# A change to a kernel

A Trainium2 kernel in raw Bass. Each change is traced through the code before it is run; then its result is given, and at the end why.

## The inputs

From the reference program:

~~~python
D_MODEL = 1024
BATCH = 1
SEQ = 256
DEPTH = 1
HEAD_DIM = 64
DIL_GROUPS = ((128, 1), (512, 4), (2048, 16))
N_DIL_GROUPS = 3
DIL_HEADS = 4
MOBA_HEADS = 8
MOBA_BLOCK = 256
MOBA_TOPK = 3
MOBA_Q_CHUNK = 16
N_SELF_HEADS = N_DIL_GROUPS * DIL_HEADS + MOBA_HEADS
REL_BUCKETS = 32
REL_MAX_DIST = 2048
N_MEM = 256
CROSS_HEADS = 4
CROSS_HEAD_DIM = 128
PEER_HEADS = 8
PEER_N_KEYS = 128
PEER_N_EXPERTS = PEER_N_KEYS * PEER_N_KEYS
PEER_KEY_DIM = 256
PEER_TOPK = 16
PEER_TOKEN_CHUNK = 128
RMS_EPS = 1e-6
NEG_INF = -1e30
DIL_WIDTH = N_DIL_GROUPS * 3 * DIL_HEADS * HEAD_DIM
MOBA_WIDTH = 3 * MOBA_HEADS * HEAD_DIM
GATE_WIDTH = 2 * D_MODEL
IN_COLS = DIL_WIDTH + MOBA_WIDTH + GATE_WIDTH
kernel_name = 'hybrid_dilated_moba_peer_layer'
_drawn_inputs = setup_inputs
def setup_inputs(seed: int = 0) -> dict:
    key = jax.random.key(seed)
    ks = jax.random.split(key, 20)
    f32 = jnp.float32
    D = D_MODEL
    def nrm(k, shape, scale):
        return jax.random.normal(k, shape, f32) * scale
    def gain(k, shape):
        return 1.0 + 0.05 * jax.random.normal(k, shape, f32)
    wa = DIL_HEADS * HEAD_DIM
    wb = MOBA_HEADS * HEAD_DIM
    wc = CROSS_HEADS * CROSS_HEAD_DIM
    return {
        'x': nrm(ks[0], (BATCH, SEQ, D), 1.0),
        'mem': nrm(ks[1], (BATCH, N_MEM, D), 1.0),
        'rel_bias': nrm(ks[2], (REL_BUCKETS, N_SELF_HEADS), 0.5),
        'g_mix': gain(ks[3], (DEPTH, D)),
        'w_in': nrm(ks[4], (DEPTH, D, IN_COLS), D ** -0.5),
        'b_gate': nrm(ks[5], (DEPTH, GATE_WIDTH), 0.02),
        'w_branch_a': nrm(ks[6], (DEPTH, wa, D), wa ** -0.5),
        'w_branch_b': nrm(ks[7], (DEPTH, wb, D), wb ** -0.5),
        'w_out': nrm(ks[8], (DEPTH, D, D), D ** -0.5),
        'g_cross': gain(ks[9], (DEPTH, D)),
        'g_mem': gain(ks[10], (DEPTH, D)),
        'w_q_cross': nrm(ks[11], (DEPTH, D, wc), D ** -0.5),
        'w_kv_cross': nrm(ks[12], (DEPTH, D, 2 * wc), D ** -0.5),
        'w_o_cross': nrm(ks[13], (DEPTH, wc, D), wc ** -0.5),
        'g_ffn': gain(ks[14], (DEPTH, D)),
        'w_q_peer': nrm(ks[15], (DEPTH, D, PEER_HEADS * PEER_KEY_DIM), D ** -0.5),
        'peer_sub_keys': nrm(ks[16], (DEPTH, 2, PEER_N_KEYS, PEER_KEY_DIM // 2), (PEER_KEY_DIM // 2) ** -0.5),
        'peer_u': nrm(ks[17], (DEPTH, PEER_N_EXPERTS, D), D ** -0.5),
        'peer_v': nrm(ks[18], (DEPTH, PEER_N_EXPERTS, D), 0.5),
        'g_final': gain(ks[19], (D,)),
    }
def setup_inputs(seed=0):
    import zlib
    import numpy as np
    out = dict(_drawn_inputs(seed))
    spreads = {}
    factors = {'b_gate': 5.849, 'g_cross': 2.932}
    for name, (base, spread) in spreads.items():
        noise = np.random.default_rng([zlib.crc32(name.encode()), seed]).standard_normal(out[name].shape)
        drawn = base * np.exp(spread * noise) if base else spread * noise
        out[name] = jnp.asarray(drawn.astype(out[name].dtype))
    for name, factor in factors.items():
        out[name] = (out[name] * factor).astype(out[name].dtype)
    return out
~~~

## The kernel

This version passes the check below. Parts that the changes do not touch are left out, as marked.

~~~python
from contextlib import ExitStack
import numpy as np
import concourse.bass as bass
from concourse import mybir
ALU = mybir.AluOpType
ACT = mybir.ActivationFunctionType
AX = mybir.AxisListType
F32 = mybir.dt.float32
F32R = mybir.dt.float32r
U32 = mybir.dt.uint32
P = 128
D = 1024
S = 256
TILES = S // P
CHUNKS = D // P
HEAD_DIM = 64
DIL_HEADS, DIL_GROUPS = 4, 3
MOBA_HEADS = 8
SELF_HEADS = DIL_HEADS * DIL_GROUPS + MOBA_HEADS
SOFTMAXES = DIL_HEADS + MOBA_HEADS
CROSS_HEADS, CROSS_DIM = 4, 128
PEER_HEADS, PEER_KEYS, TOPK = 8, 128, 16
EPS = 1e-6
MASKED = -1e30
# ... lines 25 to 31 stand in the diff
PANELS = ([f"qkv{j}" for j in range(15)] + [f"gate{j}" for j in range(8)]
          + ["branch_a", "branch_b0", "branch_b1", "kv0", "kv1"] + [f"out{j}" for j in range(4)] + ["kv2", "kv3"]
          + [f"qcross{j}" for j in range(2)] + [f"ocross{j}" for j in range(2)]
          + [f"qpeer{j}" for j in range(PEER_HEADS)])
RAW_RING = 2
SPLIT_RING = 3
RING = 8
GROUP = 2
DIAGS = 4
UNITS = TILES * PEER_HEADS
# ... lines 42 to 48 stand in the diff
QUERIES_FIRST = 3
SPLIT_AT_SLOT = 5
SPLIT_AFTER_GELU = 1
QUERY_AFTER_GROUP = 3
SCORES_AFTER_GROUP = 5
LAST_SPLIT = PANELS.index("qpeer2")
OWN_PLACE = SPLIT_RING
# ... lines 56 to 65 stand in the diff
    for n in range(ALL_FROM + TOPK):
        b = JOINS[n] if n in JOINS else waiting.pop(0)
        waiting.append(b)
        buffers.append(b)
# ... lines 70 to 73 left out
PLACE_OF = {"ocross1": OWN_PLACE, "qpeer0": PANELS.index("qcross0") % SPLIT_RING,
# ... lines 75 to 78 left out
    if PANELS[n] in PLACE_OF:
# ... lines 80 to 85 left out
    before = PANEL_BEFORE.get(name, PANELS[n - SPLIT_RING if n < LAST_SPLIT else n - 1])
# ... lines 87 to 96 left out
GATE_AFTER_TURN = {1: 2, 3: 3, 5: 4, 7: 5, 9: 6, 11: 7}
def product_order():
    order = []
    def add(name, engine):
# ... lines 101 to 110 stand in the diff
        if r in GATE_AFTER_SCORES:
            add(f"gate{GATE_AFTER_SCORES[r]}", "act")
    for r in range(SOFTMAXES + 1):
        if r < SOFTMAXES:
            for s in self_slots(r):
                add(f"probs_t{s}", ("act", "dve")[s % 2])
# ... lines 117 to 146 left out
        for half in range(2):
# ... lines 148 to 168 left out
def taken_count(name):
    return sum(1 for other, _ in PRODUCTS[:PLACE[name] + 1] if TAKER[other] == TAKER[name])
# ... lines 171 to 176 left out
def build(nc, x_in, mem_in, rel_bias, panels, keys_in, experts, gain_cols, gain_rows, ident_in,
          onehot_in, mask_in, iota_in, out):
    with ExitStack() as ctx:
        def sb(name, shape, dt=F32):
            return ctx.enter_context(nc.sbuf_tensor(name, shape, dt))
        def sem(name):
            return ctx.enter_context(nc.semaphore(name))
        line_dram = nc.dram_tensor("line_scratch", [LINE_COPIES, SELF_HEADS, LINE_PAD], F32)
        x = sb("x", [P, TILES, D])
        raw = sb("raw", [P, RAW_RING, PANEL])
# ... lines 187 to 194 left out
        ident = sb("ident", [P, P])
        gains = sb("gains", [P, 48])
        half_b = sb("half_b", [P, 16])
        iota = sb("iota", [P, PAIRS])
        keysT = sb("keysT", [P, 2, PEER_KEYS])
# ... lines 200 to 213 left out
        spare = sb("spare", [P, 1])
# ... lines 215 to 217 left out
        key_rest = sb("key_rest", [P, 2, PEER_KEYS])
        ranked = sb("ranked", [P, 2, 2, TOPK])
        ranked_i = sb("ranked_i", [P, 2, TOPK], U32)
        pairs = sb("pairs", [P, 2, PAIRS])
        pairs_rest = sb("pairs_rest", [P, PAIRS])
        top = sb("top", [P, TOPK])
        top_at = sb("top_at", [P, TOPK], U32)
        top_atf = sb("top_atf", [P, TOPK])
        expert_f = sb("expert_f", [P, TOPK])
        expert = sb("expert", [P, AHEAD, TOPK], U32)
        neg_top = sb("neg_top", [P, 1])
# ... lines 229 to 256 left out
        line = part(18944, LINE_PAD)
        line_mask = part(19328, LINE_PAD)
        onehot = part(19712, LINE_PAD)
        rel_sb = part(20096, SELF_HEADS)
        keys_rows = part(20160, 2, PEER_KEYS)
        mem_rows = part(20480, TILES, D)
        qcT = part(0, CROSS_HEADS, S)
        c_probs = part(1024, CROSS_HEADS, TILES * S)
        c_probsT = part(3072, 2, TILES * S)
        cross_xn = part(5120, TILES, D)
        ckT = part(9216, CROSS_HEADS, S)
        cV = part(10240, TILES, CROSS_HEADS * CROSS_DIM)
        pick = work[:].rearrange("p (k c) -> p k c", k=TOPK)
        ring = part(0, RING, 2 * D)
# ... lines 271 to 277 stand in the diff
        def at_buffer(b):
            return ring[:, b, :] if b < RING else late_ring[:, LATE[b - RING], :]
        def buffer_of(u, s):
            first = isinstance(u, int) and u < QUERY_UNITS
            return BUFFER_OF_SLOT[u * TOPK + s if first else ALL_FROM + s]
        def slot(u, s):
            return at_buffer(buffer_of(u, s))
        last_squares = slot(UNITS - 1, 0)[:, 0:D]
        gained = slot(UNITS - 1, 1)[:, 0:512]
        def landed_count(u, s):
# ... lines 288 to 290 left out
            before = BUFFER_OF_SLOT[:ALL_FROM].count(BUFFER_OF_SLOT[ALL_FROM + s])
            return u * 16 + 16 * (before - QUERY_UNITS + 1)
        def query_rows(h, t):
            return qpT[:, h % 2, :, (1 - t) * P:(2 - t) * P]
        def split_parts(n):
            place = split_place(n)
# ... lines 297 to 306 stand in the diff
        panel_in = [sem(f"panel_in{i}") for i in range(RAW_RING)]
        early_in = {name: sem(f"early_in_{name}") for name in LOADED_EARLY}
        w_hi_ready = sem("w_hi_ready")
        w_lo_ready = sem("w_lo_ready")
# ... lines 311 to 315 left out
        product_ready = sem("product_ready")
        taken = {"act": sem("taken_act"), "dve": sem("taken_dve")}
# ... lines 318 to 342 left out
        h_rows_ready = sem("h_rows_ready")
        route_step = sem("route_step")
        top_ready = sem("top_ready")
# ... lines 346 to 351 stand in the diff
        acts_ready = sem("acts_ready")
        diag_ready = sem("diag_ready")
        final_ready = sem("final_ready")
# ... lines 355 to 369 left out
        SMALL = 5
# ... lines 371 to 376 left out
        def wait_apart(eng, semaphore, value):
            eng.wait_ge(semaphore, value)
            eng.nop(nofuse=True)
        block = ctx.enter_context(nc.Block())
# ... lines 381 to 389 stand in the diff
            sp.dma_start(gains[:], gain_cols).then_inc(first_in, 16)
            load_panel(0)
            load_panel(1)
            sp.dma_start(iota[:], iota_in).then_inc(small_in, 16)
            sp.dma_start(rel_sb[0:rel_bias.shape[0]], rel_bias).then_inc(small_in, 16)
# ... lines 395 to 409 stand in the diff
                if name == "qkv2":
                    sp.wait_ge(taken["dve"], taken_count("line"))
                    sp.dma_start(line_dram.ap().rearrange("q h c -> h q c"),
                                 line[0:SELF_HEADS].unsqueeze(1).to_broadcast([SELF_HEADS, LINE_COPIES, LINE_PAD])
                                 ).then_inc(line_out, 16)
                if name in BIAS_AFTER:
                    a = BIAS_AFTER.index(name)
                    if a == 0:
                        sp.wait_ge(line_out, 16)
# ... lines 419 to 422 left out
                if name == "qcross0":
                    sp.wait_ge(merged_ready, CHUNKS // 2)
                    sp.dma_start(g_ffn_row, gain_rows[0:1].to_broadcast([P, D])).then_inc(rows_in, 16)
            sp.wait_ge(w_lo_ready, PANELS.index("qpeer4") + 1)
            sp.dma_start(g_final_row, gain_rows[1:2].to_broadcast([P, D])).then_inc(final_row_in, 16)
            for n, (t, half) in enumerate(((0, 0), (0, 1), (1, 1))):
                sp.wait_ge(final_ready, n + 1)
                cols = slice(half * 512, (half + 1) * 512)
                sp.dma_start(out[0, t * P:(t + 1) * P, cols], x[:, t, cols]).then_inc(out_done, 16)
            sp.wait_ge(out_done, 16 * 2 * TILES)
        @block.tensor
        def _(pe):
            def begin(name):
                n = PLACE[name]
                if n >= BANKS:
                    before = PRODUCTS[n - BANKS][0]
                    pe.wait_ge(taken[TAKER[before]], taken_count(before))
                return bank(name)
# ... lines 441 to 450 left out
            def turn(stage, xn):
                pe.wait_ge(xn_ready, NORM[stage] + 1)
                for c in range(4):
                    b = begin(f"turn_{stage}{c}")
                    for k in range(2):
                        for t in range(TILES):
                            mm = pe.transpose(b[:, k * S + t * P:k * S + (t + 1) * P],
                                              xn[:, t, (2 * c + k) * P:(2 * c + k + 1) * P], ident[:])
                    mm.then_inc(product_ready, 1)
            def channels_by_tokens(name, acts_t, stage=None):
                w = panel(name)
                b = begin(name)
                for blk in range(2):
                    for k in range(CHUNKS):
# ... lines 465 to 467 left out
                        mm = split_product(b[:, blk * S:(blk + 1) * S], cut(w, slice(None), slice(at, at + P)),
                                           cut(acts_t, slice(None), k, slice(None)), k == 0, k == CHUNKS - 1)
                mm.then_inc(product_ready, 1)
            def tokens_by_channels(name, acts_t):
                w = panel(name)
                b = begin(name)
                for t in range(TILES):
                    for k in range(CHUNKS):
                        mm = split_product(b[:, t * S:(t + 1) * S],
                                           cut(acts_t, slice(None), k, slice(t * P, (t + 1) * P)),
                                           cut(w, slice(None), slice(k * S, (k + 1) * S)), k == 0, k == CHUNKS - 1)
                mm.then_inc(product_ready, 1)
            def all_taken(name):
                for e in ("act", "dve"):
                    count = sum(1 for other, _ in PRODUCTS[:PLACE[name] + 1] if TAKER[other] == e)
                    if count:
                        pe.wait_ge(taken[e], count)
            h_pair = (h_hi, h_lo)
# ... lines 486 to 505 stand in the diff
                    b = begin(f"score{s}")
                    lo = HEAD_DIM * (head % 2)
                    q = qT[lo:lo + HEAD_DIM, head // 2, :]
                    k = kT[lo:lo + HEAD_DIM, head // 2, :]
                    pe.matmul(b[:, 0:P], q[:, 0:P], k[:, 0:P], start=True, stop=True)
                    pe.matmul(b[:, P:3 * P], q[:, P:S], k, start=True, stop=True).then_inc(product_ready, 1)
                if r in GATE_AFTER_SCORES:
                    channels_by_tokens(f"gate{GATE_AFTER_SCORES[r]}", h_pair)
            for r in range(SOFTMAXES + 1):
                if r < SOFTMAXES:
                    pe.wait_ge(probs_ready, r + 1)
                    for s in self_slots(r):
                        b = begin(f"probs_t{s}")
                        for i in range(3):
                            mm = pe.transpose(b[:, i * P:(i + 1) * P], probs[:, s, i * P:(i + 1) * P], ident[:])
                        mm.then_inc(product_ready, 1)
                if r in GATE_AFTER_TURN:
                    channels_by_tokens(f"gate{GATE_AFTER_TURN[r]}", h_pair)
                if r >= 1:
# ... lines 525 to 528 left out
                    for i, head in enumerate(heads):
# ... lines 530 to 532 left out
                        mm = pe.matmul(b[lo:lo + HEAD_DIM, P:S], v[:, 1, :], pt[:, S:3 * P],
                                       start=False, stop=(i == len(heads) - 1))
                    mm.then_inc(product_ready, 1)
            turn("mem", mem_rows)
            all_taken(f"self_o{SOFTMAXES - 1}")
            for branch, first_chunk, chunks in (("A", 0, 2), ("B", 2, 4)):
                for c in range(4):
# ... lines 540 to 542 left out
                    for i in range(2):
                        col = (2 * c + i) * P % width
                        for k in range(chunks):
                            at = k * width + col
                            mm = split_product(b[:, i * S:(i + 1) * S], cut(w, slice(None), slice(at, at + P)),
# ... lines 548 to 563 left out
            for n in range(CROSS_HEADS):
                b = begin(f"cross_score{n}")
                for t in range(TILES):
                    mm = pe.matmul(b[:, t * S:(t + 1) * S], qcT[:, n, t * P:(t + 1) * P], ckT[:, n, :],
# ... lines 568 to 575 left out
            for n in range(CROSS_HEADS + 1):
                if n < CROSS_HEADS:
                    b = begin(f"cross_probs_t{n}")
                    pe.wait_ge(c_probs_ready, n + 1)
                    for m in range(TILES):
                        for t in range(TILES):
                            mm = pe.transpose(b[:, m * S + t * P:m * S + (t + 1) * P],
                                              c_probs[:, n, t * S + m * P:t * S + (m + 1) * P], ident[:])
                    mm.then_inc(product_ready, 1)
                if n >= 1:
                    b = begin(f"cross_o{n - 1}")
                    all_taken(f"cross_probs_t{n - 1}")
                    for m in range(TILES):
                        mm = pe.matmul(b[:, 0:S], cV[:, m, (n - 1) * P:n * P],
# ... lines 590 to 593 left out
            def cross_output(t):
                for j in range(2):
                    w_high, w_low = panel(f"ocross{j}")
                    dst = y[:, t, j * 512:(j + 1) * 512]
                    for k in range(CROSS_HEADS):
# ... lines 599 to 602 left out
                        mm = pe.matmul(dst, o_low, w_high[:, cols], start=False, stop=False, skip_group_check=True)
                    mm.then_inc(product_ready, 1)
            def turn_rows(t):
                for half in range(2):
                    b = begin(f"turn{t}_{half}")
                    pe.wait_ge(taken["dve"], taken_count(f"ocross{half}_{t}"))
                    for i in range(4):
                        c = 4 * half + i
                        mm = pe.transpose(b[:, i * P:(i + 1) * P], h_rows[:, t, c * P:(c + 1) * P], ident[:])
                    mm.then_inc(product_ready, 1)
            def query(h, t):
                w = panel(f"qpeer{h}")
                b = begin(f"qpeer{h}_{t}")
                for k in range(CHUNKS):
                    if k % 4 == 0:
                        all_taken(f"turn{t}_{k // 4}")
                    mm = split_product(b[:, 0:S], cut(h_pair, slice(None), k, slice(t * P, (t + 1) * P)),
# ... lines 620 to 623 left out
                for p in range(2):
                    mm = pe.transpose(b[:, p * P:(p + 1) * P], query_rows(h, t)[:, p, :], ident[:])
# ... lines 626 to 628 left out
                for p in range(2):
                    mm = pe.matmul(b[:, p * P:(p + 1) * P], qpT[:, h % 2, p, t * P:(t + 1) * P], keysT[:, p, :],
                                   start=True, stop=True)
                mm.then_inc(product_ready, 1)
            def use_group(u, t, g):
                pe.wait_ge(diag_ready, u * (TOPK // GROUP) + (g + 1))
                for s in range(g * GROUP, (g + 1) * GROUP):
                    row = slot(u, s)
                    for half in range(2):
                        at = D + half * 512
                        mm = pe.matmul(y[:, t, half * 512:(half + 1) * 512], diag[:, s % DIAGS, :],
# ... lines 640 to 642 left out
            def key_score(h):
                b = begin(f"key_score{h}")
                all_taken(f"qpeer{h}")
                for t in range(TILES):
                    for p in range(2):
                        mm = pe.matmul(b[:, (2 * t + p) * P:(2 * t + p + 1) * P],
# ... lines 649 to 677 left out
            for s in range(SINGLES_FROM, TOPK):
                pe.wait_ge(last_diag, s - SINGLES_FROM + 1)
                row = slot(UNITS - 1, s)
                for half in range(2):
                    at = D + half * 512
                    mm = pe.matmul(y[:, 1, half * 512:(half + 1) * 512], diag[:, s % DIAGS, :],
                                   row[:, at:at + 512], start=False, stop=False, skip_group_check=True)
                    if s == TOPK - 1 and half == 0:
                        mm.then_inc(first_half_summed, 1)
                mm.then_inc(slot_free, 1)
        @block.scalar
        def _(act):
            split = [0]
            def split_panel(n):
# ... lines 692 to 698 stand in the diff
                split[0] += 1
            def pace(name):
                while split[0] <= min(PANELS.index(name) + 2, len(PANELS) - 1):
                    split_panel(split[0])
            def take(name):
                act.wait_ge(product_ready, PLACE[name] + 1)
                return bank(name)
            def took(instruction):
                instruction.then_inc(taken["act"], 1)
# ... lines 708 to 714 left out
            def roots(stage):
                n = NORM[stage]
                act.wait_ge(meansq_ready, n + 1)
                nc.scalar.activation(root[:, n, :], meansq[:, n, :], ACT.Sqrt).then_inc(root_ready, 1)
            def load_sqrt_table():
                nc.scalar.activation(spare[:, 0:1], row_sum[:, 0, 0:1], ACT.Sqrt)
            def turned(stage, dst, gain):
                for c in range(4):
                    b = take(f"turn_{stage}{c}")
                    for k in range(2):
# ... lines 725 to 745 stand in the diff
                b = take(f"gate{j}")
                for k in range(2):
                    at = 2 * j + k
                    i = nc.scalar.activation(gate_pair(j)[:, k, :], b[:, k * S:(k + 1) * S], ACT.Tanh,
                                             bias=half_b[:, at:at + 1], scale=0.5)
                took(i)
# ... lines 752 to 761 left out
            for r in range(SOFTMAXES + 1):
# ... lines 763 to 769 left out
                if r >= 1:
                    b = take(f"self_o{r - 1}")
                    self_o_high(nc.scalar.copy, r - 1, b, o_hi).then_inc(high_ready, 1)
# ... lines 773 to 935 left out
        def _(dve):
            def take(name):
                dve.wait_ge(product_ready, PLACE[name] + 1)
                return bank(name)
            def took(instruction):
                instruction.then_inc(taken["dve"], 1)
            split = [0]
            def split_panel(n):
                dve.wait_ge(w_hi_ready, n + 1)
                high, low = split_parts(n)
                nc.vector.tensor_tensor(low, raw_panel(n), high.bitcast(F32), ALU.subtract).then_inc(w_lo_ready, 1)
# ... lines 947 to 964 left out
            def turned(stage, hi, lo, gain):
                for c in range(4):
                    b = take(f"turn_{stage}{c}")
                    dve.wait_ge(high_ready, high_count(f"turn_{stage}{c}"))
                    for k in range(2):
                        n = 2 * c + k
                        i = nc.vector.scalar_tensor_tensor(lo[:, n, :], b[:, k * S:(k + 1) * S],
                                                           gains[:, gain + n:gain + n + 1],
                                                           hi[:, n, :].bitcast(F32), ALU.mult, ALU.subtract)
                    took(i)
            normalise("mix", x, mix_xn)
            dve.wait_ge(first_in, 32)
# ... lines 977 to 989 stand in the diff
                nc.vector.reciprocal(row_inv[:, r, :], row_sum[:, r, :]).then_inc(row_inv_ready, 1)
            dve.wait_ge(bias_in, 16 * (P // LINE_COPIES))
            for r in range(SOFTMAXES):
                s0, n = self_slots(r)[0], len(self_slots(r))
                for s, head in zip(self_slots(r), self_softmax_heads(r)):
                    b = take(f"score{s}")
                    nc.vector.scalar_tensor_tensor(probs[:, s, 0:P], b[:, 0:P], HEAD_DIM ** -0.5,
                                                   bias[:, head, P:S], ALU.mult, ALU.add)
                    took(nc.vector.scalar_tensor_tensor(probs[:, s, P:3 * P], b[:, P:3 * P], HEAD_DIM ** -0.5,
                                                        bias[:, head, :], ALU.mult, ALU.add))
                dve.wait_ge(taken["dve"], taken_count(f"score{s}"))
# ... lines 1001 to 1059 left out
            for h in range(CROSS_HEADS + 2):
# ... lines 1061 to 1068 left out
                if 1 <= h <= CROSS_HEADS:
                    b = take(f"cross_probs_t{h - 1}")
                    if h >= 3:
                        dve.wait_ge(product_ready, PLACE[f"cross_o{h - 3}"] + 1)
                    took(nc.vector.tensor_copy(c_probsT[:, (h - 1) % 2, :], b))
                if h >= 2:
                    b = take(f"cross_o{h - 2}")
                    dve.wait_ge(high_ready, high_count(f"cross_o{h - 2}"))
# ... lines 1077 to 1083 left out
            def turned_rows(t):
                for half in range(2):
                    b = take(f"turn{t}_{half}")
                    dve.wait_ge(high_ready, high_count(f"turn{t}_{half}"))
# ... lines 1088 to 1095 left out
            def rows_rstd(t):
                dve.wait_ge(ffn_root_ready, t + 1)
                nc.vector.reciprocal(rstd[:, FFN, t:t + 1], root[:, FFN, t:t + 1]).then_inc(ffn_rstd_ready, 1)
            split_panel(PANELS.index("qpeer0"))
            dve.wait_ge(rows_in, 16)
# ... lines 1101 to 1108 stand in the diff
            def route_step_of(u, k):
                if k == 0:
                    if isinstance(u, int) and u < PEER_HEADS:
                        dve.wait_ge(taken["act"], taken_count(f"key_score{u}_0" if u < QUERIES_FIRST
                                                              else f"key_score{u}"))
                    nc.vector.tensor_copy(key_cur[:].rearrange("p a b -> p (a b)"),
                                          scores[:, bass.ds(u * 2 * PEER_KEYS, 2 * PEER_KEYS)]
                                          ).then_inc(route_step, 1)
                elif k == 1:
                    after_step(u, 1)
                    nc.vector.max(ranked[:, 0, 0, 0:8], key_cur[:, 0, :])
                    nc.vector.max(ranked[:, 0, 1, 0:8], key_cur[:, 1, :]).then_inc(route_step, 1)
                elif k == 2:
                    after_step(u, 2)
                    nc.vector.match_replace(key_rest[:, 0, :], ranked[:, 0, 0, 0:8], key_cur[:, 0, :], -3e38)
                    nc.vector.match_replace(key_rest[:, 1, :], ranked[:, 0, 1, 0:8], key_cur[:, 1, :], -3e38
                                            ).then_inc(route_step, 1)
                elif k == 3:
                    after_step(u, 3)
                    nc.vector.max(ranked[:, 0, 0, 8:16], key_rest[:, 0, :])
                    nc.vector.max(ranked[:, 0, 1, 8:16], key_rest[:, 1, :]).then_inc(route_step, 1)
                elif k == 4:
# ... lines 1131 to 1134 left out
                    nc.vector.max_index(ranked_i[:, 1, 8:16], ranked[:, 0, 1, 8:16], key_rest[:, 1, :]
                                        ).then_inc(route_step, 1)
# ... lines 1137 to 1153 left out
                elif k == 8:
                    after_step(u, 8)
                    nc.vector.match_replace(pairs_rest[:], top[:, 0:8], pairs[:, 0, :], -3e38).then_inc(route_step, 1)
                elif k == 9:
                    after_step(u, 9)
                    nc.vector.max(top[:, 8:16], pairs_rest[:])
                    nc.vector.tensor_scalar(neg_top[:], top[:, 0:1], -1.0, None, ALU.mult).then_inc(route_step, 1)
                elif k == 10:
                    after_step(u, 10)
                    nc.vector.max_index(top_at[:, 0:8], top[:, 0:8], pairs[:, 0, :])
                    nc.vector.max_index(top_at[:, 8:16], top[:, 8:16], pairs_rest[:]).then_inc(top_ready, 1)
                elif k == 11:
                    wait_apart(dve, top_ready, u + 1)
                    nc.vector.tensor_copy(top_atf[:], top_at[:]).then_inc(route_step, 1)
                elif k == 12:
                    after_step(u, 11)
                    nc.vector.tensor_tensor(pick[:], top_atf[:].unsqueeze(2).to_broadcast([P, TOPK, PAIRS]),
                                            iota[:].unsqueeze(1).to_broadcast([P, TOPK, PAIRS]), ALU.is_equal
                                            ).then_inc(route_step, 1)
                elif k == 13:
                    after_step(u, 12)
                    nc.vector.tensor_tensor(pick[:], pick[:],
                                            pairs[:, 1, :].unsqueeze(1).to_broadcast([P, TOPK, PAIRS]), ALU.mult
                                            ).then_inc(route_step, 1)
                elif k == 14:
                    after_step(u, 13)
                    nc.vector.tensor_reduce(expert_f[:], pick[:], AX.X, ALU.add).then_inc(route_step, 1)
                elif k == 15:
                    after_step(u, 14)
                    flat = expert[:].rearrange("p a b -> p (a b)")
                    nc.vector.tensor_copy(flat[:, bass.ds((u % AHEAD) * TOPK, TOPK)], expert_f[:]
                                          ).then_inc(experts_ready, 1)
# ... lines 1186 to 1191 stand in the diff
                if not isinstance(u, int) or u:
                    nc.vector.tensor_copy(gate_now, gate_next)
                nc.vector.reciprocal(top_inv[:], top_sum[:]).then_inc(gate_step, 1)
                dve.wait_ge(gate_step, u * 2 + 1)
                nc.vector.tensor_scalar(gate_next, top_exp[:], top_inv[:, 0:1], None, ALU.mult
# ... lines 1197 to 1216 left out
            def last_weight_diag(s):
                dve.wait_ge(last_act, s - SINGLES_FROM + 1)
                dve.wait_ge(slot_free, (UNITS - 1) * TOPK + s - DIAGS + 1)
                nc.vector.tensor_scalar(diag[:, s % DIAGS, :], ident[:], acts[:, s:s + 1], gate_now[:, s:s + 1],
                                        ALU.mult, ALU.mult).then_inc(last_diag, 1)
            def use_unit(u, t, late_query=None, routed=True):
                for s in range(TOPK):
# ... lines 1224 to 1226 left out
                    if s == SPLIT_AT_SLOT and late_query is not None:
                        split_panel(PANELS.index(f"qpeer{late_query}"))
                    if isinstance(u, int) and u == 0 and s == 1:
                        gate_weights(1)
                    if routed:
                        route_step_of(u + AHEAD, s)
                weights_diag(u, TOPK // GROUP - 1)
# ... lines 1234 to 1240 stand in the diff
            rows_mean(1)
            gate_weights(0)
            rows_rstd(1)
            route(1)
# ... lines 1245 to 1247 left out
            dve.wait_ge(taken["act"], taken_count(f"key_score{PEER_HEADS - 1}"))
# ... lines 1249 to 1280 left out
            nc.vector.tensor_tensor(gained, y[:, 1, 0:512], g_final_row[:, 0:512], ALU.mult
                                    ).then_inc(scaled_by_gain, 1)
            dve.wait_ge(last_root_ready, 1)
            nc.vector.reciprocal(rstd[:, n, 1:2], root[:, n, 1:2]).then_inc(last_rstd_ready, 1)
            dve.wait_ge(last_rstd_ready, 1)
            nc.vector.scalar_tensor_tensor(x[:, 1, 512:D], y[:, 1, 512:D], rstd[:, n, 1:2], g_final_row[:, 512:D],
# ... lines 1287 to 1292 stand in the diff
                for t in range(TILES):
                    pr = probs[:, s0:s0 + n, t * P:t * P + (t + 1) * P]
                    i = nc.gpsimd.tensor_scalar(pr, pr, row_inv[:, r, t:t + 1], None, ALU.mult)
                i.then_inc(probs_ready, 1)
            for j in range(8):
                pool.wait_ge(taken["act"], taken_count(f"gate{j}"))
                g = gate_pair(j)
                nc.gpsimd.tensor_scalar(g, g, 0.5, 0.5, ALU.mult, ALU.add).then_inc(gates_ready, 1)
            for c in range(4):
                pool.wait_ge(taken["dve"], taken_count(f"branchB{c}"))
# ... lines 1303 to 1310 left out
            def issue(u, s, parity):
                nc.gpsimd.indirect_dma_start(
                    out=slot(u, s), out_offset=None, in_=experts,
# ... lines 1314 to 1322 stand in the diff
                        pool.wait_ge(taken["dve"], taken_count("ocross1_1"))
                    if n == FIRST_BUFFERS.index(10):
                        pool.wait_ge(product_ready, PLACE["qpeer1_1"] + 1)
                    if n in JOINS:
                        early = [name for name in LOADED_EARLY if LOADED_EARLY[name] == JOINS[n]][0]
                        pool.wait_ge(w_lo_ready, PANELS.index(early) + 1)
# ... lines 1329 to 1331 left out
            def gather_unit(u, parity, joins=()):
                pool.wait_ge(experts_ready, u + 1)
                for s in range(TOPK):
                    n = ALL_FROM + s
                    if n in joins:
                        pool.wait_ge(product_ready, PLACE[f"qpeer{PEER_HEADS - 1}"] + 1)
# ... lines 1338 to 1372 left out
def shape_constants():
    bucket = distance_buckets()
    onehot = np.zeros((32, LINE_PAD), np.float32)
# ... lines 1376 to 1380 left out
        onehot[bucket[dist], at] = 1.0
# ... lines 1382 to 1386 left out
    iota = np.broadcast_to(np.arange(PAIRS, dtype=np.float32), (P, PAIRS)).copy()
    return np.eye(P, dtype=np.float32), onehot, mask, iota
# ... lines 1389 to 1391 left out
def kernel(**inputs):
# ... lines 1393 to 1397 left out
    panels = np.ascontiguousarray(np.concatenate([
# ... lines 1399 to 1404 left out
    ident, onehot, mask, iota = shape_constants()
# ... lines 1406 to 1420 left out
~~~

## The check

Each version is built for the chip and then run in the instruction-level simulator with its race detector on. The run must end, and the outputs must be finite and agree with the reference within bounds. A version can fail by a data race, a semaphore race, a deadlock, NaN or inf, wrong values, a read of memory that it has not written, or a refusal by the build. The simulator fills memory that was never written with NaN and refuses most reads of bytes that still belong to an earlier tile.

## Change 1, to the kernel above

~~~diff
--- before.py
+++ after.py
@@ -25,7 +25,9 @@
 LINE = 383
 LINE_PAD = 384
 LINE_COPIES = 16
-BIAS_AFTER = [f"qkv{4 + a}" for a in range(P // LINE_COPIES)]
+BIAS_AFTER = [f"qkv{j}" for j in (4, 5, 7, 8, 9, 11, 12, 13)]
+MEM_AFTER = "qkv14"
+MEM_NORM_AT = 13
 PAIR_ROWS = [(0, 1, 16), (1, 1, 8), (2, 1, 5), (3, 1, 4), (4, 1, 3), (5, 3, 2), (8, 8, 1)]
 PAIRS = sum(n * w for _, n, w in PAIR_ROWS)
 PANEL = 2048
@@ -42,7 +44,7 @@
 SLOTS = UNITS * TOPK
 BUFFERS = 16
 SINGLES_FROM = 12
-OWN_PLACE_OVER = 2
+OWN_PLACE_OVER = 1
 GAIN_ROW_OVER = 5
 AHEAD = 2
 SOFTMAX_AFTER = 6
@@ -56,10 +58,12 @@
 QUERY_UNITS = PEER_HEADS - QUERIES_FIRST
 ALL_FROM = QUERY_UNITS * TOPK
 BANKS = 4
-LOADED_EARLY = {"qpeer5": 6, "qpeer6": 7, "qpeer7": 8}
-EARLY_BEHIND = {"kv0": "qpeer5", "kv1": "qpeer6", "qpeer2": "qpeer7"}
-FIRST_BUFFERS = [0, 1, 2, 3, 4, 5, 9, 10, 11, 12, 13]
-JOINS = {48: 6, 64: 7, ALL_FROM + 5: 8, ALL_FROM + 6: 14, ALL_FROM + 7: 15}
+OVER_SCORES = "over_scores"
+LOADED_EARLY = {"qpeer2": OVER_SCORES, "qpeer5": 6, "qpeer6": 7, "qpeer7": 1}
+EARLY_BEHIND = {"kv0": "qpeer5", "kv1": "qpeer6", "kv2": "qpeer2", "qpeer1": "qpeer7"}
+RAW_LOADED = [name for name in PANELS if name not in LOADED_EARLY]
+FIRST_BUFFERS = [0, 8, 2, 3, 4, 5, 9, 10, 11, 12, 13]
+JOINS = {48: 6, 64: 7, ALL_FROM + 5: 1, ALL_FROM + 6: 14, ALL_FROM + 7: 15}
 def ring_order():
     waiting, user = list(FIRST_BUFFERS), {}
     buffers, before = [], []
@@ -101,10 +105,11 @@
         order.append((name, engine))
     for c in range(4):
         add(f"turn_mix{c}", "both")
-    add("line", "dve")
-    add("keys", "act")
     for j in range(15):
         add(f"qkv{j}", "act")
+        if j == 0:
+            add("line", "dve")
+            add("keys", "act")
     for r in range(SOFTMAXES):
         for s in self_slots(r):
             add(f"score{s}", "dve")
@@ -271,7 +276,7 @@
         scores = arena[:, 16384:16384 + TILES * PEER_HEADS * 2 * PEER_KEYS]
         h_rows = part(20480, TILES, D)
         g_ffn_row = part(11264, D)
-        g_final_row = raw[:, (len(PANELS) - 2) % RAW_RING, 0:D]
+        g_final_row = raw[:, RAW_LOADED.index("qpeer4") % RAW_RING, 0:D]
         LATE = [2 * SPLIT_RING, 2 * SPLIT_RING + 1] + [
             i * SPLIT_RING + j for j in range(SPLIT_RING) if j != LAST_PLACE for i in range(2)] + [
             i * SPLIT_RING + LAST_PLACE for i in range(2)]
@@ -297,10 +302,14 @@
             return (own_hi[:], own_lo[:]) if place == OWN_PLACE else (w_hi[:, place, :], w_lo[:, place, :])
         def raw_panel(n):
             name = PANELS[n]
-            return at_buffer(LOADED_EARLY[name]) if name in LOADED_EARLY else raw[:, n % RAW_RING, :]
+            if name not in LOADED_EARLY:
+                return raw[:, RAW_LOADED.index(name) % RAW_RING, :]
+            place = LOADED_EARLY[name]
+            return scores[:, PEER_HEADS * 2 * PEER_KEYS:] if place == OVER_SCORES else at_buffer(place)
         ps = ctx.enter_context(nc.psum_tensor("ps", [P, BANKS, 512], F32))
         y = ctx.enter_context(nc.psum_tensor("y", [P, TILES, D], F32))
         first_in = sem("first_in")
+        spare_set = sem("spare_set")
         small_in = sem("small_in")
         x_loaded = [sem(f"x_loaded{t}") for t in range(TILES)]
         mem_loaded = sem("mem_loaded")
@@ -346,6 +355,7 @@
         top_exp_ready = sem("top_exp_ready")
         gate_step = sem("gate_step")
         experts_ready = sem("experts_ready")
+        first_experts_ready = sem("first_experts_ready")
         slot_in = [sem(f"slot_in{i}") for i in range(BUFFERS)]
         slot_free = sem("slot_free")
         dots_ready = sem("dots_ready")
@@ -381,9 +391,10 @@
         @block.sync
         def _(sp):
             def load_panel(n):
-                if n >= RAW_RING:
-                    sp.wait_ge(w_lo_ready, n - RAW_RING + 1)
-                sp.dma_start(raw[:, n % RAW_RING, :], panels[n]).then_inc(panel_in[n % RAW_RING], 16)
+                i = RAW_LOADED.index(PANELS[n])
+                if i >= RAW_RING:
+                    sp.wait_ge(w_lo_ready, PANELS.index(RAW_LOADED[i - RAW_RING]) + 1)
+                sp.dma_start(raw_panel(n), panels[n]).then_inc(panel_in[i % RAW_RING], 16)
             for t in range(TILES):
                 sp.dma_start(x[:, t, :], x_in[0, t * P:(t + 1) * P, :]).then_inc(x_loaded[t], 16)
             sp.dma_start(ident[:], ident_in).then_inc(first_in, 16)
@@ -395,15 +406,16 @@
             sp.dma_start(onehot[0:rel_bias.shape[0]], onehot_in).then_inc(small_in, 16)
             sp.dma_start(line_mask[0:SELF_HEADS], mask_in).then_inc(small_in, 16)
             sp.dma_start(keys_rows, keys_in.rearrange("p k c -> k p c")).then_inc(small_in, 16)
-            sp.dma_start(mem_rows, mem_in.rearrange("b (t p) d -> p (b t) d", p=P)).then_inc(mem_loaded, 16)
             for n, name in enumerate(PANELS):
                 if n < RAW_RING:
                     continue
                 if name not in LOADED_EARLY:
                     load_panel(n)
+                if name == MEM_AFTER:
+                    sp.dma_start(mem_rows, mem_in.rearrange("b (t p) d -> p (b t) d", p=P)).then_inc(mem_loaded, 16)
                 if name in EARLY_BEHIND:
                     early = EARLY_BEHIND[name]
-                    last_use = "ocross1_1" if early == "qpeer7" else f"probs_t{SELF_HEADS - 1}"
+                    last_use = f"cross_o{CROSS_HEADS - 1}" if early == "qpeer7" else f"probs_t{SELF_HEADS - 1}"
                     sp.wait_ge(product_ready, PLACE[last_use] + 1)
                     sp.dma_start(raw_panel(PANELS.index(early)), panels[PANELS.index(early)]
                                  ).then_inc(early_in[early], 16)
@@ -486,20 +498,21 @@
             o = (o_hi, o_lo)
             pe.wait_ge(first_in, 32)
             turn("mix", mix_xn)
-            pe.wait_ge(small_in, 16 * SMALL)
-            nb = rel_bias.shape[0]
-            b = begin("line")
-            pe.matmul(b[0:SELF_HEADS, 0:LINE_PAD], rel_sb[0:nb], onehot[0:nb],
-                      start=True, stop=True).then_inc(product_ready, 1)
-            b = begin("keys")
-            for p in range(2):
-                mm = pe.transpose(b[:, p * P:(p + 1) * P], keys_rows[:, p, :], ident[:])
-            mm.then_inc(product_ready, 1)
             for j in range(15):
                 if j in VALUE_PANELS:
                     tokens_by_channels(f"qkv{j}", h_pair)
                 else:
                     channels_by_tokens(f"qkv{j}", h_pair, "mix" if j == 0 else None)
+                if j == 0:
+                    pe.wait_ge(small_in, 16 * SMALL)
+                    nb = rel_bias.shape[0]
+                    b = begin("line")
+                    pe.matmul(b[0:SELF_HEADS, 0:LINE_PAD], rel_sb[0:nb], onehot[0:nb],
+                              start=True, stop=True).then_inc(product_ready, 1)
+                    b = begin("keys")
+                    for p in range(2):
+                        mm = pe.transpose(b[:, p * P:(p + 1) * P], keys_rows[:, p, :], ident[:])
+                    mm.then_inc(product_ready, 1)
             all_taken("qkv14")
             for r in range(SOFTMAXES):
                 for s, head in zip(self_slots(r), self_softmax_heads(r)):
@@ -692,7 +705,8 @@
                 if PANELS[n] in LOADED_EARLY:
                     act.wait_ge(early_in[PANELS[n]], 16)
                 else:
-                    act.wait_ge(panel_in[n % RAW_RING], 16 * (n // RAW_RING + 1))
+                    i = RAW_LOADED.index(PANELS[n])
+                    act.wait_ge(panel_in[i % RAW_RING], 16 * (i // RAW_RING + 1))
                 if n >= SPLIT_RING:
                     act.wait_ge(product_ready, PLACE[place_free_behind(n)] + 1)
                 nc.scalar.copy(split_parts(n)[0], raw_panel(n)).then_inc(w_hi_ready, 1)
@@ -725,21 +739,24 @@
                         i = nc.scalar.activation(dst[:, 2 * c + k, :], b[:, k * S:(k + 1) * S], ACT.Copy,
                                                  scale=gains[:, gain + 2 * c + k:gain + 2 * c + k + 1])
                     i.then_inc(high_ready, 1)
+            act.wait_ge(spare_set, 1)
+            nc.scalar.activation(spare[:, 0:1], spare[:, 0:1], ACT.Sqrt)
             squares("mix", x)
             roots("mix")
             act.wait_ge(first_in, 32)
             split_panel(0)
             turned("mix", h_hi, CHUNKS)
-            b = take("keys")
-            took(nc.scalar.copy(keysT[:].rearrange("p a b -> p (a b)"), b[:, 0:2 * P]))
             for j in range(15):
                 pace(f"qkv{j}")
-                if j == 1:
+                if j == MEM_NORM_AT:
                     act.wait_ge(mem_loaded, 16)
                     squares("mem", mem_rows)
                     roots("mem")
                 b = take(f"qkv{j}")
                 took(copy_qkv(nc.scalar.copy, j, b, qT, kT, vv))
+                if j == 0:
+                    b = take("keys")
+                    took(nc.scalar.copy(keysT[:].rearrange("p a b -> p (a b)"), b[:, 0:2 * P]))
             act.wait_ge(half_b_ready, 1)
             def take_gate(j):
                 pace(f"gate{j}")
@@ -977,13 +994,14 @@
             nc.vector.tensor_scalar(half_b[:], gains[:, 32:48], 0.5, None, ALU.mult).then_inc(half_b_ready, 1)
             split_panel(0)
             turned("mix", h_hi, h_lo, CHUNKS)
-            dve.wait_ge(small_in, 16 * SMALL)
-            b = take("line")
-            took(nc.vector.tensor_tensor(line[0:SELF_HEADS], b[0:SELF_HEADS, 0:LINE_PAD], line_mask[0:SELF_HEADS],
-                                         ALU.add))
             for j in range(15):
                 pace(f"qkv{j}")
-                if j == 1:
+                if j == 0:
+                    dve.wait_ge(small_in, 16 * SMALL)
+                    b = take("line")
+                    took(nc.vector.tensor_tensor(line[0:SELF_HEADS], b[0:SELF_HEADS, 0:LINE_PAD],
+                                                 line_mask[0:SELF_HEADS], ALU.add))
+                if j == MEM_NORM_AT:
                     normalise("mem", mem_rows, mem_rows)
             def self_inverse(r):
                 dve.wait_ge(exp_ready, r + 1)
@@ -1101,8 +1119,8 @@
             gained_rows(0)
             turned_rows(0)
             rows_mean(0)
+            rows_rstd(0)
             split_panel(PANELS.index("qpeer1"))
-            rows_rstd(0)
             STEPS = 14
             def after_step(u, k):
                 wait_apart(dve, route_step, u * STEPS + k)
@@ -1186,6 +1204,58 @@
             def route(u):
                 for k in range(16):
                     route_step_of(u, k)
+            def route_first():
+                dve.wait_ge(taken["act"], taken_count("key_score0_0"))
+                now = scores[:, 0:2 * PEER_KEYS].rearrange("p (a k) -> p a k", a=2)
+                half = TOPK // 2
+                def equal(picks):
+                    return nc.vector.tensor_tensor(pick[:, picks], top_atf[:, picks].unsqueeze(2).to_broadcast(
+                        [P, half, PAIRS]), iota[:].unsqueeze(1).to_broadcast([P, half, PAIRS]), ALU.is_equal)
+                def times_pairs(picks):
+                    return nc.vector.tensor_tensor(pick[:, picks], pick[:, picks], pairs[:, 1, :].unsqueeze(
+                        1).to_broadcast([P, half, PAIRS]), ALU.mult)
+                best, rest = slice(0, half), slice(half, TOPK)
+                nc.vector.max(ranked[:, 0, 0, best], now[:, 0, :])
+                nc.vector.max(ranked[:, 0, 1, best], now[:, 1, :]).then_inc(route_step, 1)
+                after_step(0, 1)
+                nc.vector.match_replace(key_rest[:, 0, :], ranked[:, 0, 0, best], now[:, 0, :], -3e38)
+                nc.vector.match_replace(key_rest[:, 1, :], ranked[:, 0, 1, best], now[:, 1, :], -3e38
+                                        ).then_inc(route_step, 1)
+                after_step(0, 2)
+                nc.vector.max(ranked[:, 0, 0, rest], key_rest[:, 0, :])
+                nc.vector.max(ranked[:, 0, 1, rest], key_rest[:, 1, :]).then_inc(route_step, 1)
+                after_step(0, 3)
+                nc.vector.max_index(ranked_i[:, 0, best], ranked[:, 0, 0, best], now[:, 0, :])
+                nc.vector.max_index(ranked_i[:, 1, best], ranked[:, 0, 1, best], now[:, 1, :])
+                nc.vector.max_index(ranked_i[:, 0, rest], ranked[:, 0, 0, rest], key_rest[:, 0, :])
+                nc.vector.max_index(ranked_i[:, 1, rest], ranked[:, 0, 1, rest], key_rest[:, 1, :]
+                                    ).then_inc(route_step, 1)
+                for k in (5, 6, 7):
+                    route_step_of(0, k)
+                after_step(0, 7)
+                nc.vector.max_index(top_at[:, best], top[:, best], pairs[:, 0, :])
+                nc.vector.match_replace(pairs_rest[:], top[:, best], pairs[:, 0, :], -3e38).then_inc(route_step, 1)
+                after_step(0, 8)
+                nc.vector.tensor_copy(top_atf[:, best], top_at[:, best])
+                nc.vector.max(top[:, rest], pairs_rest[:])
+                nc.vector.tensor_scalar(neg_top[:], top[:, 0:1], -1.0, None, ALU.mult).then_inc(route_step, 1)
+                after_step(0, 9)
+                nc.vector.max_index(top_at[:, rest], top[:, rest], pairs_rest[:]).then_inc(top_ready, 1)
+                equal(best).then_inc(route_step, 1)
+                after_step(0, 10)
+                times_pairs(best)
+                wait_apart(dve, top_ready, 1)
+                nc.vector.tensor_copy(top_atf[:, rest], top_at[:, rest]).then_inc(route_step, 1)
+                after_step(0, 11)
+                nc.vector.tensor_reduce(expert_f[:, best], pick[:, best], AX.X, ALU.add)
+                equal(rest).then_inc(route_step, 1)
+                after_step(0, 12)
+                nc.vector.tensor_copy(expert[:, 0, best], expert_f[:, best]).then_inc(first_experts_ready, 1)
+                times_pairs(rest).then_inc(route_step, 1)
+                after_step(0, 13)
+                nc.vector.tensor_reduce(expert_f[:, rest], pick[:, rest], AX.X, ALU.add).then_inc(route_step, 1)
+                after_step(0, 14)
+                nc.vector.tensor_copy(expert[:, 0, rest], expert_f[:, rest]).then_inc(experts_ready, 1)
             gate_now, gate_next = gate[:, 0, :], gate[:, 1, :]
             def gate_weights(u):
                 dve.wait_ge(top_exp_ready, u + 1)
@@ -1234,7 +1304,7 @@
                 dve.wait_ge(diag_ready, u * (TOPK // GROUP) + TOPK // GROUP)
                 if routed:
                     gate_weights(u + AHEAD)
-            route(0)
+            route_first()
             gained_rows(1)
             split_panel(PANELS.index("qpeer2"))
             turned_rows(1)
@@ -1287,6 +1357,7 @@
                                            ALU.mult, ALU.mult).then_inc(final_ready, 1)
         @block.gpsimd
         def _(pool):
+            nc.gpsimd.memset(spare[:], 1.0).then_inc(spare_set, 1)
             for r in range(SOFTMAXES):
                 pool.wait_ge(row_inv_ready, r + 1)
                 s0, n = self_slots(r)[0], len(self_slots(r))
@@ -1314,9 +1385,12 @@
                     in_offset=bass.IndirectOffsetOnAxis(ap=expert[:, parity, s:s + 1], axis=0),
                 ).then_inc(slot_in[buffer_of(u, s)], 16)
             for u in range(QUERY_UNITS):
-                pool.wait_ge(experts_ready, u + 1)
                 for s in range(TOPK):
                     n = u * TOPK + s
+                    if n == 0:
+                        pool.wait_ge(first_experts_ready, 1)
+                    elif s == (TOPK // 2 if u == 0 else 0):
+                        pool.wait_ge(experts_ready, u + 1)
                     if n == OWN_PLACE_OVER:
                         pool.wait_ge(product_ready, PLACE["ocross1_1"] + 1)
                     if n == GAIN_ROW_OVER:
~~~

### Trace

1. The hunks in the diff's order.
   - Constants: `BIAS_AFTER` becomes eight scattered qkv panels. `MEM_AFTER` and `MEM_NORM_AT` are new.
   - `OWN_PLACE_OVER` goes from 2 to 1.
   - `LOADED_EARLY` gains qpeer2 over the second half of `scores`, and qpeer7 moves to buffer 1. `RAW_LOADED`, `FIRST_BUFFERS` and `JOINS` follow.
   - Product order: line and keys move behind qkv0.
   - `g_final_row` and `raw_panel` are indexed by `RAW_LOADED`.
   - New semaphores: `spare_set` and `first_experts_ready`.
   - SP: `load_panel` is re-indexed, the mem load moves, and qpeer7 waits on a new last use.
   - PE: line and keys move after qkv0.
   - ACT: `panel_in` is re-indexed, an early Sqrt on `spare` is added, mem norm goes at 13 and keys go after qkv0.
   - DVE: line goes after `pace("qkv0")`, mem norm goes at 13, and `rows_rstd(0)` is swapped with a split.
   - DVE: `route_first` replaces `route(0)`.
   - Pool: memset of `spare`, and split waits for the first gathers.

2. Does the moved line product deadlock the first panels? DVE runs `pace("qkv0")` before line. The printed ACT `pace` splits up to panel 2. SP loads panel 2 after `w_lo_ready` for qkv0, and only then reaches `sp.wait_ge(taken["dve"], taken_count("line"))`. Panel 2 therefore arrives without needing line. PE issues qkv0, line, keys. ACT takes qkv0 and then keys; DVE takes line. These agree with `PRODUCTS`, so `taken_count` stays aligned.

3. Mem norm. SP loads qkv14 behind `w_lo_ready` of qkv12, then issues the mem load. At j = 13 ACT's `pace` wants panel 15 (gate0), which SP loads after mem, behind the split of qkv13. That split was made at an earlier pace. `act.wait_ge(mem_loaded, 16)` is then satisfiable, and `turn("mem", ...)` comes after all self attention. Some of the arena's other parts are left out of the print.

4. Raw ring. Removing qpeer2 from `RAW_LOADED` makes consecutive indices alternate, and each load waits for the low split of the panel two before it in that list. ACT waits `16 * (i // RAW_RING + 1)` on the same index, which matches. `g_final_row` takes qpeer4's raw place after `w_lo_ready` reaches `PANELS.index("qpeer4") + 1`, so the raw bytes are already consumed.

5. qpeer2 over scores. `scores` spans arena columns 16384 to 20479, and its second half starts at 18432. Line, its mask, onehot, `rel_sb` and `keys_rows` (through 20415) lie there. SP waits for `probs_t{SELF_HEADS - 1}`, which follows line and keys. Writes of the second tile's scores depend on turn1, whose DVE work follows `split_panel(PANELS.index("qpeer2"))` in program order. Nothing printed breaks this; the remaining owners of columns 18432 to 18943 are left out.

6. qpeer7 into buffer 1. Buffer 1 is columns 2048 to 4095, over `c_probs` (1024 to 3071) and `c_probsT` (3072 to 4095). The wait on `cross_o3` comes after the last PE read of both. `FIRST_BUFFERS` no longer holds 1, and its join waits for the early panel's split or for the last qpeer product. This closes.

7. `spare`: Pool writes [P, 1] with `memset(...).then_inc(spare_set, 1)`, and ACT waits for 1 before the in-place Sqrt. Pool may write SBUF, and the operand is initialised. This closes.

8. Pool's gathers: at n = 0 it waits `first_experts_ready` 1, at u = 0 and s = 8 it waits `experts_ready` 1, and at u ≥ 1 and s = 0 it waits u + 1. `route_first` writes `expert[:, 0, best]` before the first increment and `rest` before the second. The condition is consistent.

9. Now the `route_step` ledger, first for the unchanged path. k = 0 copies scores to `key_cur` and increments: 1. k = 1 waits 1 and gives 2. k = 2 gives 3. k = 3 gives 4. k = 4 gives 5. k = 8 waits 8, k = 9 waits 9 and k = 10 waits 10. k = 11 brings 11, since k = 12 waits 11. k = 12, 13 and 14 bring 12, 13 and 14, equal to `STEPS = 14`. So k = 5, 6 and 7 together add exactly three increments, from 5 to 8.

10. The same ledger for `route_first`, u = 0. There is no key_cur copy. The two `max` give 1, `match_replace` gives 2, the second `max` pair gives 3, and the four `max_index` give 4. Then comes `for k in (5, 6, 7): route_step_of(0, k)`. The three shared steps would make 7, and `after_step(0, 7)` follows. Later increments: match_replace 8, neg_top 9, `equal(best)` 10, top_atf copy 11, `equal(rest)` 12, times 13, reduce 14. The total still equals `STEPS`, so route 1 would start from the right base.

11. Can the shared steps 5, 6 and 7 pass inside `route_first`? They were not edited: the hunks at old lines 1101 and 1186 both carry an offset of 18, so nothing between them changed. Their bodies (1137 to 1153) are left out. In the old path, k = 5 starts with five increments already issued, and the last is from the `max_index` that fills `ranked_i`. Every printed waiting step through k = 10 uses its own number: 1, 2, 3, 8, 9, 10. The natural wait of k = 5 is `after_step(u, 5)`, that is `route_step >= 5`.

12. Could these hidden steps wait for less? k = 8 reads `top[:, 0:8]` and `pairs[:, 0, :]` after 8. Between k = 4 and k = 8, `ranked_i` must become pair indices, pair scores must be formed, and the maximum of the pairs taken. The Trainium skill on the VectorE says that the DRAIN "does not make a same-engine read-after-write safe" and that AWS's compiler treats such a pair as needing a semaphore. A step reading `ranked_i` must therefore wait for 5 in the old path, and one reading what k = 6 wrote must wait for 7. In `route_first` the counts on entry to k = 5, 6 and 7 are 4, 5 and 6. Unless every one of the three waits for at least one less than its own number, DVE stops.

13. Can anyone else raise `route_step`? In the printed lines only DVE does, in `route_step_of` and `route_first`. `after_step` is a wait on DVE's own queue, so later DVE instructions cannot lift it. With 4 on the semaphore and 5 required, DVE stands for ever. `first_experts_ready` and `experts_ready` never come, Pool waits at n = 0, and SP waits on `final_ready`.

14. The rest of `route_first`, briefly. `equal(best)` reads `top_atf` after step 9, whose predecessor copy precedes `tensor_scalar` with its increment. `top_ready` reaches 1 before `wait_apart(dve, top_ready, 1)`. `expert_f[:, best]` is waited at step 12 through the later `equal(rest)`. `now` is a legal two-plane view of 256 score columns. No earlier fault shows.

15. Weighing: the memory moves, panel indices and gather waits close as far as they are printed. The shared steps keep absolute step numbers while `route_first` reaches them one increment short. That would hold on every schedule. The only doubt is that the three wait lines are unprinted. The forecast is a hang of the vector engine at the fifth routing step of unit 0.

Verdict before the run: it deadlocks (chance of passing: 12 in 100).

### Result

The version deadlocked.

~~~text
DeadlockException: Deadlock detected!
simulate(): machine quiescent with 15 timeline(s) still parked — deadlock:
  Core 0: DVE waits for an instruction of its own.
  The program has branches, so an instruction said to be still to come may never run.
  Core 0: DVE is stuck at I-4464 (EventSemaphore, just before kernel.py:1157): route_step (Sem148) is 4 and must be >= 5. DVE I-4466 (TensorCopy, kernel.py:1158) would add 1, but comes 2 instructions after this wait, on the same engine; 121 more instructions would add to it.
  Core 0: ACT is stuck at I-3716 (Activation, kernel.py:859): top_ready (Sem149) is 0 and must be >= 1. DVE I-4490 (MaxIndex, kernel.py:1243) would add 1, but comes 21 instructions after I-4464, where DVE is stuck; 8 more instructions would add to it.
  Core 0: SP is stuck at I-166 (DMACopy, kernel.py:439): w_lo_ready (Sem113) is 40 and must be
~~~

## Trying a fix

Steps 10 and 13 found it: DVE's 4 is the count after `route_first`'s four `max_index`; 5 is shared step 5's wait. ACT's `top_ready`, 0 for 1, follows; SP's line is cut. Subtracting one during shared steps preserves the fourteen.

~~~diff
--- before.py
+++ after.py
@@ -1123,6 +1123,7 @@
             split_panel(PANELS.index("qpeer1"))
             STEPS = 14
+            steps_saved = [0]
             def after_step(u, k):
-                wait_apart(dve, route_step, u * STEPS + k)
+                wait_apart(dve, route_step, u * STEPS + (k - steps_saved[0]))
             def route_step_of(u, k):
                 if k == 0:
@@ -1231,6 +1232,8 @@
                 nc.vector.max_index(ranked_i[:, 1, rest], ranked[:, 0, 1, rest], key_rest[:, 1, :]
                                     ).then_inc(route_step, 1)
+                steps_saved[0] = 1
                 for k in (5, 6, 7):
                     route_step_of(0, k)
+                steps_saved[0] = 0
                 after_step(0, 7)
                 nc.vector.max_index(top_at[:, best], top[:, best], pairs[:, 0, :])
~~~

The shared steps now wait for 4, 5 and 6, each the full count already issued, so dependencies stay ordered. They leave 7, which the next wait expects, and the total remains 14 for unit 1. The left-out bodies likely use `after_step` and one increment each. The remaining risk is a fault further on, in the moved panels, gather buffers or overlays, that the hang hid. Chance of passing: 84 in 100.

The patched version passed the check.

The run confirms that the shared steps pass at one less and that 14 still serves unit 1; the patched version was not run on a chip. The patch cures the fault and gives up no part of the change. That all three shared waits go through `after_step`, with one increment each, was inferred from left-out bodies; the pass agrees.

## Why change 1 failed

A step shared by two paths may wait for an absolute count on a semaphore that only its own engine raises if, on each path, at least that many increments are issued before it and the count covers the earlier reads and writes that the step depends on. The rule comes from the code's counts. Before the change `route(0)` ran all steps, the key copy of k = 0 included, so each step number up to k = 10 equalled the increments made before it.

On a chip (not run) the run would hang: the Trainium skill's page on debugging hangs lists unsatisfiable semaphore waits as a cause, and its TensorE page calls VectorE's queue strict FIFO.

The trace in hindsight. Steps 9 to 12 decided it, and both ledgers recount correctly.

Step 13 is false in "SP waits on `final_ready`": the message parks SP at a DMACopy with `w_lo_ready` at 40. Likely this is the `g_final_row` load, which needs `PANELS.index("qpeer4") + 1` = 43 and stands before the `final_ready` waits.

Steps 11 and 12 inferred the left-out waits of k = 5 to 7. The message confirms 5 for the first; those of 6 and 7 were not reached, and the pass agrees with the inference. Step 5 left columns 18432 to 18943 open; the patched version keeps that placement, and the check raised no objection to it. No second fault showed.

To carry over. When a special first pass drops a step but still calls shared steps that wait on absolute semaphore counts, recount the increments on entry to each shared step; an unchanged final total of 14 does not show that the counts in between agree.
